# A change to a kernel

A Trainium2 kernel in raw Bass. Each change is traced through the code before it is run; then its result is given, and at the end why.

## The inputs

From the reference program:

~~~python
D_MODEL = 1024
BATCH = 1
SEQ = 256
DEPTH = 2
GRID_W = 64
CTX_LEN = 256
HEAD_DIM = 64
ROPE_THETA = 10000.0
NORM_EPS = 1e-6
Q_BLOCK = 128
A_HEADS = 8
A_KV_HEADS = 2
A_Q_W = A_HEADS * HEAD_DIM
A_KV_W = A_KV_HEADS * HEAD_DIM
B_HEADS = 8
B_Q_LORA = 384
B_KV_LORA = 256
B_NOPE = 64
B_ROPE = 32
B_V = 64
C_HEADS = 8
C_W = C_HEADS * HEAD_DIM
C_DECAY_LORA = 64
C_AAA_LORA = 64
C_GATE_LORA = 128
C_GN_EPS = 64e-5
D_HEADS = 8
D_W = D_HEADS * HEAD_DIM
NA_ROWS = 8
NA_COLS = 16
N_BRANCH = 4
BRANCH_W = 512
D_FF = 4 * D_MODEL
A_IN = A_Q_W + 2 * A_KV_W
B_IN = B_Q_LORA + B_KV_LORA + B_ROPE
C_IN = 3 * C_W + 2 * C_DECAY_LORA + 2 * C_AAA_LORA + C_GATE_LORA
D_IN = 3 * D_W
GATE_IN = N_BRANCH * D_MODEL
N_IN = A_IN + B_IN + C_IN + D_IN + GATE_IN
kernel_name = 'hybrid_prefix_flow_block'
~~~

The reference program's inputs, by name, type and shape:

~~~text
x: float32 [1, 256, 1024]
c: float32 [1, 1024]
ctx: float32 [1, 256, 1024]
c_ctx: float32 [1024]
w_ada: float32 [2, 1024, 6144]
b_ada: float32 [2, 6144]
g_norm1: float32 [2, 1024]
g_norm2: float32 [2, 1024]
w_in: float32 [2, 1024, 8992]
a_q_gain: float32 [2, 64]
a_k_gain: float32 [2, 64]
b_q_gain: float32 [2, 384]
b_kv_gain: float32 [2, 256]
b_w_q_up: float32 [2, 384, 768]
b_w_kv_up: float32 [2, 256, 1024]
c_mu: float32 [2, 1920]
c_w0: float32 [2, 2, 512]
c_w_decay: float32 [2, 2, 64, 512]
c_a0: float32 [2, 2, 512]
c_w_aaa: float32 [2, 2, 64, 512]
c_w_gate: float32 [2, 128, 512]
c_k_k: float32 [2, 512]
c_k_a: float32 [2, 512]
c_r_k: float32 [2, 8, 64]
c_gn_w: float32 [2, 512]
c_gn_b: float32 [2, 512]
d_rel_bias: float32 [2, 8, 15, 31]
w_branch: float32 [2, 4, 512, 1024]
w_out: float32 [2, 1024, 1024]
w_mlp1: float32 [2, 1024, 4096]
w_mlp2: float32 [2, 4096, 1024]
g_final: float32 [1024]
~~~

## The kernel

This version passes the check below. Parts that the changes do not touch are left out, as marked.

~~~python
import numpy as np
from contextlib import ExitStack
import concourse.bass as bass
from concourse import mybir
P = 128
D_MODEL, DEPTH = 1024, 2
CTX, SEQ = 256, 256
T = CTX + SEQ
KT = D_MODEL // P
D_FF = 4 * D_MODEL
HEADS, HD = 8, 64
PAIRS = HEADS // 2
B_QL, B_KVL, B_NOPE, B_ROPE = 384, 256, 64, 32
B_QD = B_NOPE + B_ROPE
# ... lines 15 to 28 left out
N_MERGE, N_OUT, N_UP, N_DOWN = 48, 8, 32, 32
N_PANELS = N_ADA + N_C + N_A + N_B + N_D + N_MERGE + N_OUT + N_UP + N_DOWN
P_ADA, P_C, P_A, P_B, P_D, P_MERGE, P_OUT, P_UP, P_DOWN = (
# ... lines 32 to 42 left out
G_ID, G_ONE, G_BLK, G_EPS = 0, P, 2 * P, 3 * P
# ... lines 44 to 157 left out
    tok = np.arange(SEQ)
    pos = (tok // GRID_W, tok % GRID_W)
    def rotary(base, width, perm, cos, sin):
        half = width // 4
# ... lines 162 to 177 left out
        before = (i < t_) if d == 0 else (i > t_)
        at = d * R_DIR
# ... lines 180 to 196 left out
class Stage:
    def __init__(self, name, steps, turns=None, **parts):
        self.name, self.steps, self.turns, self.parts, self.placed = name, steps, turns, parts, 0
def build(nc, x_t, c_cols, panels, vectors, small_b, small_c, bias_d, const_g, const_t, const_r, out_t):
# ... lines 201 to 211 left out
        def at(self, n):
            return self.base + n
    def sem(name, total=None):
        base = totals.get(name, 0)
        if total is not None:
            totals[name] = base + total
        return Sem(name, base if total is not None else 0)
    own = {}
    def link(e, instruction):
        step = own[id(e)]
        step[1] += 1
        instruction.then_inc(step[0], 1)
        e.wait_ge(step[0], step[1])
# ... lines 225 to 228 left out
        def take(self, e, n=None):
            n = self.filled if n is None else n
            self.filled = n + 1
            freed = self.free.at(max(n + 1 - len(self.banks), 0))
            if freed > 0:
                e.wait_ge(self.free.h, freed)
            return psum[:, self.banks[n % len(self.banks)], :]
        def arrived(self, e, n=None):
            n = self.emptied if n is None else n
            self.emptied = n + 1
            e.wait_ge(self.full.h, self.full.at(n + 1))
            return psum[:, self.banks[n % len(self.banks)], :]
# ... lines 241 to 253 left out
        def take(self, e, n):
            t = self.turn[n]
            if t >= 2:
                e.wait_ge(Turns.free[t % 2].h, t // 2)
            return psum[:, 6 + t % 2, :]
        def arrived(self, e, n):
            t = self.turn[n]
            e.wait_ge(Turns.full.h, t + 1)
            return psum[:, 6 + t % 2, :]
# ... lines 263 to 266 left out
    psum = ctx.enter_context(nc.psum_tensor("psum", [P, 8, 512], f32))
# ... lines 268 to 273 left out
    mod = sb("modulation", DEPTH * 48 * 2)[:, :].rearrange("p (l j s) -> p l j s", l=DEPTH, s=2)
# ... lines 275 to 279 left out
    norm_cols = sb("norm_cols", 8)
# ... lines 281 to 283 left out
    eps, gn_eps = gc[:, G_EPS:G_EPS + 1], gc[:, G_EPS + 1:G_EPS + 2]
# ... lines 285 to 297 left out
    def carver(at, end=None):
        pos = [at]
        def take(*shape):
            ap = carve(pos[0], *shape)
            n = 1
            for s in shape:
                n *= s
            pos[0] += n
            assert end is None or pos[0] <= end, (pos[0], end)
            return ap
        return take, pos
# ... lines 309 to 313 left out
        def take(self, l, at):
            n = len(self.order)
            self.order.append((l, at))
            return ring[:, n % SLOTS, :, :], panel_in[n % SLOTS], 16 * (n // SLOTS + 1)
    panel_in = [sem(f"panel_in_{s}") for s in range(SLOTS)]
    panels_begun = sem("panels_begun")
    early_in = [sem(f"early_in_{g}") for g in range(4)]
    early = carve(EARLY, 16, PANEL).rearrange("p n (k m) -> p n k m", k=KT)
    stream = Panels()
    def mm(out, lhsT, rhs, start, stop, check=False):
        return nc.tensor.matmul(out, lhsT, rhs, start=start, stop=stop, skip_group_check=check)
    def idle(n):
        for _ in range(n):
            yield
    def panel_fm(e, banks, l, at, src, tok, ready=None, n=None):
        ps = banks.take(e, n)
        w, slot_in, n_in = stream.take(l, at)
# ... lines 331 to 344 left out
        def wait(self, e, k):
            if k not in self.skipped:
                e.wait_ge(self.act.h, self.act.at(k + 1 - sum(t < k for t in self.skipped)))
            if k in self.tiles:
                e.wait_ge(self.dve.h, self.dve.at(self.tiles.index(k) + 1))
    def panel_tm(e, banks, l, at):
        ps = banks.take(e)
        w, slot_in, n_in = stream.take(l, at)
# ... lines 353 to 363 left out
    mod_ready = sem("mod_ready")
    def stage_start():
        silu_done, c_tanh, padded = sem("silu_done"), sem("c_tanh"), sem("c_padded")
        def pool(e):
            e.dma_start(csil[:, 0, :], c_cols).then_inc(c_in.h, 16)
            e.dma_start(gc[:, :], const_g).then_inc(small_in.h, 16)
            e.dma_start(vec[:, :, :], vectors.rearrange("l p n -> p l n")).then_inc(small_in.h, 16)
            nc.gpsimd.memset(csil_wide, 0.0).then_inc(padded.h, 1)
            yield
        def act(e):
            e.wait_ge(c_in.h, c_in.at(16))
            nc.scalar.activation(csil[:, 1, :], csil[:, 0, :], ACT.Tanh, scale=0.5).then_inc(c_tanh.h, 1)
            yield
# ... lines 377 to 392 left out
        def pe(e):
            e.wait_ge(silu_done.h, silu_done.at(1))
            e.wait_ge(small_in.h, small_in.at(32))
            yield
# ... lines 397 to 430 left out
        def act(e):
            for n, g in enumerate(groups):
                yield from idle(4 if late else 3)
                ps = rows.arrived(e, row_of(n))
                nc.scalar.activation(ada_rows[:, g % 2, :], ps[:, :P], ACT.Copy).then_inc(rows.freed(row_of(n)), 1)
                yield from idle(1 if late else 2)
# ... lines 437 to 458 left out
    def token_sums(bank, src, n, first):
        for tt in range(n // P):
            p = mm(psum[:, bank, 2 * tt:2 * tt + 2], src[:, tt * P:(tt + 1) * P], ones[:, 0:2], first and tt == 0, not first, check=True)
        return p
    def stage_squares(name, acc, bank, base):
        squared, added = sem(name + "_squared", KT), sem(name + "_added", KT - 2)
        def act(e):
            e.wait_ge(small_in.h, small_in.at(32))
            nc.scalar.activation(norm_cols[:, 0:1], eps, ACT.Sqrt)
            for k in range(KT):
                if k % 4 == 0:
                    e.wait_ge(x_in[k // 4].h, 16)
                nc.scalar.activation(h[:, k, :], x[:, k, :], ACT.Square).then_inc(squared.h, 1)
            yield
            yield
        def pe(e):
            yield
            e.wait_ge(added.h, added.at(KT - 2))
            token_sums(bank, acc, T, True)
            e.wait_ge(squared.h, squared.at(KT))
            token_sums(bank, h[:, KT - 1, :], T, False).then_inc(base.h, 1)
            yield
        def dve(e):
            for k in range(1, KT - 1):
                e.wait_ge(squared.h, squared.at(k + 1))
                if k > 1:
                    e.wait_ge(added.h, added.at(k - 1))
                nc.vector.tensor_tensor(acc, h[:, 0, :] if k == 1 else acc, h[:, k, :], ALU.add).then_inc(added.h, 1)
            yield
            yield
        return Stage(name, 2, pe=pe, act=act, dve=dve)
    def stage_scale(name, l, tok, bank, sums_full, final=False, share=None):
# ... lines 491 to 494 left out
        def act(e):
            e.wait_ge(sums_full.h, sums_full.at(1))
            nc.scalar.activation(cols, psum[:, bank, :2 * n // P], ACT.Sqrt, bias=eps, scale=1.0 / D_MODEL).then_inc(rooted.h, 1)
            yield
            yield
        def pe(e):
            yield
            e.wait_ge(inverted.h, inverted.at(1))
            for tt in range(n // P):
                p = mm(psum[:, bank, tt * P:(tt + 1) * P], norm_cols[:, 2 * tt:2 * tt + 1].broadcast_to([P, P]), ident, True, True)
            p.then_inc(spread_out.h, 1)
            yield
        def dve(e):
# ... lines 508 to 511 left out
            for k in range(KT):
# ... lines 513 to 517 left out
                if share and k in share[0].tiles:
                    ready, of, which = share
# ... lines 520 to 539 left out
    def stage_attention(kind, l, q_of, k_of, v_of, out, bias, prob, probT, begin):
# ... lines 541 to 550 left out
        def pe(e):
            for s in range(n_items + 3):
                if s < n_items:
                    g, qt = items[s]
                    t, half, nk = groups[g]
# ... lines 556 to 561 left out
                if s >= 3 and (s - 3) % 2 == 1:
                    n = s - 3
                    g = items[n][0]
                    t, half, nk = groups[g]
# ... lines 566 to 583 left out
        def dve(e):
            for s in range(n_items + 3):
                if s < n_items:
                    g, qt = items[s]
                    t, half, nk = groups[g]
# ... lines 589 to 605 left out
                if s >= 3 and (s - 3) % 2 == 1:
                    g = items[s - 3][0]
                    t, half, nk = groups[g]
# ... lines 609 to 636 left out
    def stage_a(l, at, ready, loadable, turned):
# ... lines 638 to 642 left out
        proj, sums, rots, vb = (Banks("a_" + n, b, t) for n, b, t in
                                (("proj", [0, 1, 2], 5), ("sums", [3], 5), ("rots", [4], 5), ("values", [5], 1)))
        squared, normed, rotated = sem("a_squared", 5), sem("a_normed", 5), sem("a_rotated", 5)
        def pool(e):
            e.wait_ge(loadable[0].h, loadable[0].at(loadable[1]))
            e.dma_start(consts, const_t).then_inc(consts_t_in.h, 16)
            yield from idle(50)
# ... lines 650 to 716 left out
    def stage_b(l, at, loadable):
# ... lines 718 to 727 left out
        ups = (("nope", 0), ("rope", 0), ("nope", 1), ("turn", 0), ("rope", 1), ("nope", 2), ("turn", 1), ("nope", 3))
        taken = {u: 11 + n for n, u in enumerate(ups)}
        groups = ((0, 3, B_QL, "b_q", nq), (3, 2, B_KVL, "b_kv", T))
        squared, normed, rotated, k_filled, added, inverted = (sem("b_" + n, t) for n, t in (
            ("squared", 5), ("normed", 5), ("rotated", 3), ("k_filled", 1), ("added", 1), ("inverted", 2)))
        width = [nq] * 3 + [T] * 3
        def pool(e):
            e.wait_ge(loadable[0].h, loadable[0].at(loadable[1]))
            e.dma_start(small, small_b[l]).then_inc(small_b_in.h, 16)
            yield from idle(15)
            e.wait_ge(squared.h, squared.at(2))
            nc.gpsimd.tensor_tensor(sq[:, 0, :nq], sq[:, 0, :nq], sq[:, 1, :nq], ALU.add).then_inc(added.h, 1)
            yield from idle(39)
            e.wait_ge(rotated.h, rotated.at(1))
            for hd in range(8):
                p = nc.gpsimd.tensor_copy(k[64:96, hd, :], kr[64:96, :])
            p.then_inc(k_filled.h, 1)
            yield from idle(15)
        def pe(e):
            def sums(g):
# ... lines 748 to 810 left out
        def act(e):
            def root(g):
                _, _, wide, _, nw = groups[g]
# ... lines 814 to 865 left out
        def dve(e):
# ... lines 867 to 870 left out
            def normalise(g):
                j0, n, _, gain, nw = groups[g]
# ... lines 873 to 897 left out
            for kind, j in ups:
                if kind == "turn":
# ... lines 900 to 902 left out
                    for i in range(4):
                        part = slice(32 * i, 32 * i + 32)
# ... lines 905 to 920 left out
        def pool(e):
            e.wait_ge(up_done[0].h, up_done[0].at(up_done[1]))
            e.dma_start(bias, bias_d[l].rearrange("a p h k -> p a h k")).then_inc(bias_in.h, 16)
            yield from idle(96)
        def pe(e):
            for j in range(8):
                yield from panel_fm(e, b, l, P_D + j, h, qw if j < 4 else full_row)
            for j in range(4):
                yield from panel_tm(e, b, l, P_D + 8 + j)
        def act(e):
            e.wait_ge(a_done[0].h, a_done[0].at(a_done[1]))
            for j in range(12):
                yield from idle(7)
                ps = b.arrived(e)
                if j < 4:
                    nc.scalar.activation(q[:, j, :], ps[:, :nq], ACT.Copy, scale=HD ** -0.5).then_inc(b.free.h, 1)
                elif j < 8:
                    nc.scalar.activation(k[:, j - 4, :], ps, ACT.Copy).then_inc(b.free.h, 1)
                else:
                    nc.scalar.activation(v[:, :, j - 8, :], ps.rearrange("p (a b) -> p a b", a=4), ACT.Copy).then_inc(b.free.h, 1)
                yield
# ... lines 942 to 946 left out
    def stage_branch(l, i, tok, src, y, gate, part, src_ready=None):
        n = tok.stop - tok.start
        place = MERGE_ORDER.index(i)
# ... lines 950 to 953 left out
        def pe(e):
            for mp in range(KT // 2):
                for g in range(2):
                    yield from panel_fm(e, turns, l, P_MERGE + 12 * place + 3 * mp + g, h, tok, n=gate_of(2 * mp + g))
                w, slot_in, n_in = stream.take(l, P_MERGE + 12 * place + 3 * mp + 2)
# ... lines 959 to 970 left out
        def act(e):
            for mp in range(KT // 2):
                for g in range(2):
                    yield from idle(7)
                    m = 2 * mp + g
                    ps = turns.arrived(e, gate_of(m))
                    if m >= 2:
                        turns.wait_freed(e, prod_of(m - 2))
                    nc.scalar.activation(gate[:, g, :n], ps[:, :n], ACT.Tanh, scale=0.5).then_inc(turns.freed(gate_of(m)), 1)
                    yield
                yield from idle(8)
# ... lines 982 to 1001 left out
    def stage_c(l, at, panels_of, v_read=None, loadable=None):
        pad, kept_part = at["c_pad"], at["c_kept"]
        first = n_mixed[0]
# ... lines 1005 to 1010 left out
        two = lambda a: a.rearrange("p (s t) -> p s t", s=2)
        def pool(e):
            if lora:
                e.wait_ge(loadable[0].h, loadable[0].at(loadable[1]))
                e.dma_start(at["c_small"], small_c[l]).then_inc(rwkv_in.h, 16)
                e.dma_start(at["c_consts"], const_r).then_inc(rwkv_in.h, 16)
                nc.gpsimd.memset(pad.rearrange("p a s t -> p (a s t)"), 0.0).then_inc(borders.h, 1)
            yield from idle(steps)
        def pe(e):
            for n, (j, _) in enumerate(panels_of):
                yield from panel_fm(e, turns, l, P_C + j, h, mid if lat_only(j) else full_row, n=n)
            yield from idle(2 * lora)
# ... lines 1023 to 1070 left out
    def stage_pair(l, ft, at, z, lora, n_z, lora_ready, attended=None):
# ... lines 1072 to 1100 left out
        half = (slice(0, 64), slice(64, 128))
# ... lines 1102 to 1104 left out
        both = lambda a: a.unsqueeze(1).broadcast_to([P, 2, T])
# ... lines 1106 to 1173 left out
        def prep_act(e):
# ... lines 1175 to 1184 left out
            nc.scalar.activation(norms[0], psum[:, 3, 0:8], ACT.Sqrt).then_inc(s_root.h, 1)
# ... lines 1186 to 1208 left out
        def prep_dve(e):
# ... lines 1210 to 1235 left out
            nc.vector.tensor_tensor(dl_i[:, 4:7, 1], mid_d[:, 1, 7:4:-1], mid_d[:, 1, 6:3:-1], ALU.add).then_inc(s_dl.h, 1)
            yield
            nc.vector.tensor_tensor(L3, L3, mid_d.unsqueeze(3).broadcast_to([P, 2, NCH, CHUNK]), ALU.subtract).then_inc(s_mid.h, 1)
# ... lines 1239 to 1265 left out
            nc.vector.tensor_tensor(kssum, ka[:, 0, :], ka[:, 1, :], ALU.add).then_inc(s_kak.h, 1)
# ... lines 1267 to 1405 left out
        def core_act(e):
# ... lines 1407 to 1421 left out
            for j in range(1, LEVELS):
                bb = 2 if j % 2 else 0
                e.wait_ge(b_full.h, b_full.at(j))
                nc.scalar.activation(B[:, :, :T // 2], psum[:, bb:bb + 2, :T // 2], ACT.Copy).then_inc(b_copied.h, 1)
# ... lines 1426 to 1438 left out
            for n in range(2):
                e.wait_ge(pu_full.h, pu_full.at(n + 1))
                nc.scalar.activation(flat4(pu[:, 0, 4 * n:4 * n + 4]), psum[:, 2 * n, :], ACT.Copy)
                nc.scalar.activation(flat4(pu[half[1], 1, 4 * n:4 * n + 4]), psum[half[0], 2 * n + 1, :], ACT.Copy).then_inc(pu_copied.h, 1)
# ... lines 1443 to 1460 left out
        def core_dve(e):
# ... lines 1462 to 1496 left out
            for n in range(2):
                e.wait_ge(pu_full.h, pu_full.at(n + 1))
                nc.vector.tensor_copy(flat4(pu[half[0], 1, 4 * n:4 * n + 4]), psum[half[1], 2 * n + 1, :]).then_inc(pu_crossed.h, 1)
            yield
            pieces = lambda n: psum[:, 2 * n:2 * n + 2, :].rearrange("p d (c a t) -> p d c a t", c=4, a=2)
            for n in range(2):
                e.wait_ge(gq_full.h, gq_full.at(n + 1))
                part = slice(4 * n, 4 * n + 4)
# ... lines 1505 to 1525 left out
        core = Stage(f"core{l}{ft}", RAW + LEVEL_STEPS + JOIN + SCAN, pe=core_pe, act=core_act, dve=core_dve, pool=core_pool)
# ... lines 1527 to 1543 left out
        def close_act(e):
            e.wait_ge(y_full.h, y_full.at(1))
            nc.scalar.activation(y, psum[:, 4, rows], ACT.Copy).then_inc(y_copied.h, 1)
# ... lines 1547 to 1549 left out
            nc.scalar.activation(sq[:, :n_y], y, ACT.Square).then_inc(s_ysq.h, 1)
            yield
            e.wait_ge(s_var.h, s_var.at(1))
            nc.scalar.activation(norms[1][:, :n_y // CHUNK], psum[:, 4, 0:n_y // CHUNK], ACT.Sqrt, bias=gn_eps, scale=1.0 / HD).then_inc(s_std.h, 1)
            yield
            yield from idle(CLOSE - 4)
        def close_dve(e):
            e.wait_ge(y_copied.h, y_copied.at(1))
            nc.vector.tensor_tensor(y, y, psum[:, 5, rows], ALU.add).then_inc(y_sum.h, 1)
            yield
            e.wait_ge(s_mean.h, s_mean.at(1))
            nc.vector.scalar_tensor_tensor(y, psum[:, 4, :n_y], -1.0 / HD, y, ALU.mult, ALU.add).then_inc(s_cent.h, 1)
# ... lines 1562 to 1581 left out
    def residual(e, outs, m, l, scale, tok, done):
# ... lines 1583 to 1587 left out
        p.then_inc(outs.free.h, 1)
    def stage_out(l, tok, y, summed, reloaded, scanned, acc):
        n = tok.stop - tok.start
        outs = Banks("outs", [4, 5], KT)
        squared, added, sums_full = sem("out_squared", KT), sem("out_added", KT - 2), sem("norm_sums", 1)
        def sum_up(e):
            e.wait_ge(added.h, added.at(KT - 2))
            token_sums(6, acc[:, :n], n, True)
            e.wait_ge(squared.h, squared.at(KT))
            token_sums(6, h[:, KT - 1, tok], n, False).then_inc(sums_full.h, 1)
        def add(e, k):
            e.wait_ge(squared.h, squared.at(k + 1))
            if k > 1:
                e.wait_ge(added.h, added.at(k - 1))
            nc.vector.tensor_tensor(acc[:, :n], h[:, 0, tok] if k == 1 else acc[:, :n], h[:, k, tok], ALU.add).then_inc(added.h, 1)
        def pool(e):
            if reloaded is not None:
                e.wait_ge(scanned.h, scanned.at(1))
                e.dma_start(x, x_t.rearrange("(k p) t -> p k t", p=P)).then_inc(reloaded.h, 16)
            yield from idle(8 * KT + 1)
        def pe(e):
            for m in range(KT):
                ps = outs.take(e)
                w, slot_in, n_in = stream.take(l, P_OUT + m)
                e.wait_ge(slot_in.h, n_in)
                for k in range(KT):
# ... lines 1614 to 1616 left out
                    if k == 0:
                        p.then_inc(panels_begun.h, 1)
                    if k == KT - 1:
                        p.then_inc(outs.full.h, 1)
# ... lines 1621 to 1623 left out
        def act(e):
            nc.scalar.activation(norm_cols[:, 0:1], eps, ACT.Sqrt)
            for m in range(KT):
                yield from idle(7)
                e.wait_ge(outs.free.h, outs.free.at(m + 1))
                nc.scalar.activation(h[:, m, tok], x[:, m, tok], ACT.Square).then_inc(squared.h, 1)
                yield
            yield
        def dve(e):
            if reloaded is not None:
                e.wait_ge(reloaded.h, 16)
            e.wait_ge(mod_ready.h, mod_ready.at(4 * l + 2))
            for m in range(KT):
                yield from idle(7)
                if m >= 2:
                    add(e, m - 1)
                residual(e, outs, m, l, lambda m, s: half_gate[:, l, m, s:s + 1], tok, None)
                yield
            yield
# ... lines 1643 to 1650 stand in the diff
            e.wait_ge(squared.h, squared.at(KT))
            token_sums(6, h[:, KT - 1, tok], n, False).then_inc(sums_full.h, 1)
        def add(e, k):
            e.wait_ge(squared.h, squared.at(k + 1))
            if k > 1:
                e.wait_ge(added.h, added.at(k - 1))
            nc.vector.tensor_tensor(acc[:, :n], h[:, 0, tok] if k == 1 else acc[:, :n], h[:, k, tok], ALU.add).then_inc(added.h, 1)
        def pe(e):
            for j in range(N_UP):
                yield from panel_fm(e, ups, l, P_UP + j, h, tok, ready if j == 0 else None)
            for m in range(KT):
                ps = outs.take(e)
                for q in range(4):
                    w, slot_in, n_in = stream.take(l, P_DOWN + 4 * m + q)
                    e.wait_ge(slot_in.h, n_in)
                    for k in range(KT):
                        if m == 0:
                            e.wait_ge(hid_ready.h, hid_ready.at(8 * q + k + 1))
                        p = mm(ps[:, :n], w[:, k, :], hid[:, 8 * q + k, :n], q == 0 and k == 0, q == 3 and k == 7)
                        if k == 0:
                            p.then_inc(panels_begun.h, 1)
                p.then_inc(outs.full.h, 1)
# ... lines 1673 to 1675 left out
        def act(e):
            for j in range(N_UP):
                yield from idle(7)
                ps = ups.arrived(e)
                if j >= 2:
                    e.wait_ge(hid_ready.h, hid_ready.at(j - 1))
                nc.scalar.activation(relu[:, j % 2, :n], ps[:, :n], ACT.Relu).then_inc(ups.free.h, 1)
                yield
            for m in range(KT):
                e.wait_ge(outs.free.h, outs.free.at(m + 1))
                nc.scalar.activation(h[:, m, tok], x[:, m, tok], ACT.Square).then_inc(squared.h, 1)
                yield
            yield
        def dve(e):
            for j in range(N_UP):
                yield from idle(7)
                e.wait_ge(ups.free.h, ups.free.at(j + 1))
                r = relu[:, j % 2, :n]
                nc.vector.tensor_tensor(hid[:, j, :n], r, r, ALU.mult).then_inc(hid_ready.h, 1)
                yield
            e.wait_ge(mod_ready.h, mod_ready.at(4 * l + 4))
            for m in range(KT):
                if m >= 2:
                    add(e, m - 1)
                residual(e, outs, m, l, lambda m, s: mod[:, l, 40 + m, s:s + 1], tok, None)
# ... lines 1701 to 1706 stand in the diff
        if stage.turns is not None:
            for step in range(stage.placed, stage.placed + n):
                stage.turns.passed(step)
        stage.placed += n
        if n:
            plan.append((stage, n))
        return n
    def barrier():
        plan.append((None, 0))
    def fill(atoms, n):
        while n > 0 and atoms:
            done = place(atoms[0][0], min(n, atoms[0][1]))
# ... lines 1719 to 1728 left out
    def layout(l):
        ow = T if l < DEPTH - 1 else SEQ
        at = {}
        take, pos = carver(KT * T)
# ... lines 1733 to 1736 left out
        take, pos = carver(one)
# ... lines 1738 to 1742 left out
        if l < DEPTH - 1:
            early, _ = carver(0, KT * T)
            lora, _ = carver(KT * T, KT * T + 12 * T)
            side, _ = carver(KT * T + 20 * T, KT * T + 28 * T)
            late, _ = carver(0, KT * T)
            at["d_q"], at["d_k"] = late(4, T), late(4, T)
            at["d_v"] = carve(KT * T + 20 * T, 4, 4, P)
        else:
            start = pos[0]
            early, pos = carver(start)
            lora, _ = carver(KT * T, KT * T + KT * ow + 4 * ow)
            side = early
            late, _ = carver(start)
# ... lines 1756 to 1760 left out
        late_lora = lora if l < DEPTH - 1 else early
# ... lines 1762 to 1767 left out
        if l < DEPTH - 1:
            places = [(0, KT * T, ("p_bk", "p_ar0")), (KT * T + KT * ow + 4 * ow, one, ("p_ar1",)),
                      (one, ARENA, [n for n in names if n not in ("p_bk", "p_ar0", "p_ar1")])]
        else:
            b_k, prob, t_consts = one + 8192, one + N_SB + 8 * ow + 8 * T + 4 * 512, start - N_TC - 2 * SEQ
            late_end = start + 4 * ow + 4 * T + 4 * 512
            places = [(one, b_k, ("p_bk", "p_ar0", "p_ar1", "p_X", "p_kk", "p_rs")),
                      (b_k, prob, ("c_rkv", "c_pad", "p_cols", "p_nrm")),
                      (prob, t_consts, ("p_m13", "p_vt", "p_bm", "p_kt")),
                      (t_consts, start, ("c_small",)),
                      (start, late_end, ("p_kssum", "p_lw", "p_Le")),
                      (late_end, ARENA, ("c_consts", "c_lora", "c_kept"))]
        for begin, end, group in places:
            take, _ = carver(begin, end)
# ... lines 1782 to 1788 stand in the diff
    rstd0 = carve(KT * T, T)
    place(stage_start())
    squares = stage_squares("x", rstd0, 0, start_sums)
    first = stage_ada(0, range(0, 4), ROW3, TURN3)
    place(squares, 1)
    place(first, 5)
    place(squares)
    stage, scaled = stage_scale("norm1_0", 0, full_row, 0, start_sums)
    place(stage, 1)
    place(first, 5)
    place(stage)
    place(first)
    ready = Ready("norm", (), ())
    stage = stage_modulate("norm1_0", 0, 0, full_row, scaled, ready)
    place(stage)
    loadable = (mod_ready, 1)
    def layer(l, ready, loadable, behind):
        tok = full_row if l < DEPTH - 1 else mid
        at = layout(l)
        off = tok.start
        stage, begin_a = stage_a(l, at, ready, loadable, [s.parts["turned"] for s in behind])
# ... lines 1810 to 1814 left out
        for _ in range(2):
# ... lines 1816 to 1818 left out
        att, a_done, _ = stage_attention("A", l, lambda t, i, qt: at["a_q"][64 * i:64 * i + 64, t, qt * P - off:(qt + 1) * P - off],
# ... lines 1820 to 1822 left out
        rest = [whole(b_stage)]
        weave(att, rest, [2 if l < DEPTH - 1 else 3] * att.steps)
        fill(rest, 1000)
        att, b_done, _ = stage_attention("B", l, lambda t, i, qt: at["b_q"][:B_QD, 2 * t + i, qt * P - off:(qt + 1) * P - off],
# ... lines 1827 to 1830 left out
        rest = [whole(d_stage)]
        weave(att, rest, [5] * att.steps)
        fill(rest, 1000)
        att, _, d_done = stage_attention("D", l, lambda t, i, qt: at["d_q"][64 * i:64 * i + 64, t, qt * P - off:(qt + 1) * P - off],
# ... lines 1835 to 1840 left out
        merge, _ = stage_branch(l, 0, tok, at["o_a"], at["y"], at["gate"], at["part"])
        lora_stage, _, lora_ready = stage_c(l, at, lora_panels, loadable=b_done)
        first_stage, n_z, _ = stage_c(l, at, panels_of(0))
        if l < DEPTH - 1:
            rest = [whole(merge)]
            weave(att, rest, [5] * att.steps)
            fill(rest, 1000)
            barrier()
            place(lora_stage)
            place(first_stage)
            attended = None
        else:
            rest = [whole(lora_stage), whole(first_stage)]
            weave(att, rest, [5] * att.steps)
            fill(rest, 1000)
            attended = d_done
        pairs, projected = [], [None]
        for p in range(PAIRS):
            if p:
                stage, n_z, _ = stage_c(l, at, panels_of(p), pairs[p - 2][4] if p > 1 else None)
# ... lines 1861 to 1867 stand in the diff
            for mp in range(KT // 2):
                for n in range(3):
# ... lines 1870 to 1876 stand in the diff
        if group:
            others.append([group.pop(), 1])
        others.insert(0, whole(projected[1]))
        weave(pairs[0][0], others, [2 if l < DEPTH - 1 else 3] * PREP)
        assert projected[1].placed == projected[1].steps
        total = sum(n for _, n in others) + 8 * 6
        given = 0
        for p in range(PAIRS):
            prep, core, close = pairs[p][:3]
            share = total * (p + 1) // PAIRS - given
            given += share
            if 0 < p < PAIRS - 1:
                others.insert(1 if others[0][1] < 8 else 0, whole(projected[p + 1]))
            for tick, n in enumerate(spread(share, CORE_FILL)):
# ... lines 1891 to 1893 left out
                if p < PAIRS - 1 and tick > RAW + LEVEL_STEPS:
                    while projected[p + 1].placed < projected[p + 1].steps:
                        fill(others, 1)
                    place(pairs[p + 1][0], 1 if tick == RAW + LEVEL_STEPS + 1 else 2)
                fill(others, n)
        scanned, closed = pairs[-1][3], pairs[-1][5]
        stage, summed = stage_branch(l, 2, tok, at["o_c"], at["y"], at["gate"], at["part"], closed)
        others.append([stage, 16])
        weave(pairs[-1][2], others, [2] * CLOSE)
        fill(others, 1000)
        place(stage)
        stage, sums = stage_out(l, tok, at["y"], summed, x_again if l == 0 else None, scanned, at["rstd"])
# ... lines 1906 to 1912 stand in the diff
        place(norm)
        for stage in behind:
# ... lines 1915 to 1930 stand in the diff
            place(norm)
            place(behind[0], 3)
            norm = stage_modulate("norm1_1", 1, 0, full_row, scaled, ready)
        else:
            behind = []
            norm, ready = stage_scale("final", l, tok, 6, sums, final=True)
        place(norm)
        return ready, loadable, behind
    behind = []
    for l in range(DEPTH):
        ready, loadable, behind = layer(l, ready, loadable, behind)
    stage_end = sem("stage_end")
    ENGINES = 4
    n_barriers = sum(s is None for s, _ in plan)
    def run(eng, key):
        own[id(eng)] = [sem(key + "_steps").h, 0]
        programs, ended, n_end = {}, {}, 0
        for stage, n in plan:
            if stage is None:
# ... lines 1950 to 1960 left out
    with ctx, nc.Block() as block:
        @block.tensor
        def _(eng):
            run(eng, "pe")
        @block.scalar
        def _(eng):
            run(eng, "act")
        @block.vector
        def _(eng):
            run(eng, "dve")
        @block.gpsimd
        def _(eng):
            run(eng, "pool")
        @block.sync
        def _(eng):
# ... lines 1976 to 1979 left out
            for n, (l, i) in enumerate(stream.order):
                slot = n % SLOTS
                if n >= SLOTS:
                    eng.wait_ge(panels_begun.h, n - SLOTS + 2)
                eng.dma_start(ring[:, slot, :, :], panels[l, i].rearrange("p (k m) -> p k m", k=KT)).then_inc(panel_in[slot].h, 16)
            for k in range(KT):
                eng.wait_ge(ready.h, ready.at(k + 1))
                eng.dma_start(out_t[k * P:(k + 1) * P, :], h[:, k, mid]).then_inc(sem("stored").h, 16)
            eng.wait_ge(sem("stored").h, 16 * KT)
# ... lines 1989 to 2012 left out
~~~

## The check

Each version is built for the chip and then run in the instruction-level simulator with its race detector on. The run must end, and the outputs must be finite and agree with the reference within bounds. A version can fail by a data race, a semaphore race, a deadlock, NaN or inf, wrong values, a read of memory that it has not written, or a refusal by the build. The simulator fills memory that was never written with NaN and refuses most reads of bytes that still belong to an earlier tile. The race detector takes semaphore waits and drains, with what follows from them, as order. Queue order serves between TensorE's matmuls and transposes, except in the row-tile case below; on another engine it does not order a compute instruction's write after an earlier compute instruction's read, whatever the distance. It also counts as data races, when nothing orders them, two engines on one PSUM bank and 32-partition quadrant, reads included; two matmuls from different row tiles of one tiling mode into one bank and quadrant; and two Pool instructions in which different Q7 cores both read or both write the same 16 partitions, the cores being counted from each operand's start partition. A wait on an engine's compute instruction covers its earlier compute instructions. Most reads of SBUF or PSUM bytes last written under another tensor's name are refused, padding included.

## Change 1, to the kernel above

~~~diff
--- before.py
+++ after.py
@@ -1643,8 +1643,8 @@
         return Stage(f"out{l}", 8 * KT + 1, pe=pe, act=act, dve=dve, pool=pool), sums_full
     def stage_mlp(l, tok, hid, relu, ready, acc):
         n = tok.stop - tok.start
-        ups, outs = Banks("mlp_ups", [0, 1, 2], N_UP), Banks("mlp_outs", [4, 5], KT)
-        hid_ready, squared, added, sums_full = sem("mlp_hidden", N_UP), sem("mlp_squared", KT), sem("mlp_added", KT - 2), sem("norm_sums", 1)
+        ups, outs = Banks("mlp_ups", [0, 1, 2], N_UP), Banks("outs", [4, 5], KT)
+        hid_ready, squared, added, sums_full = sem("mlp_hidden", N_UP), sem("out_squared", KT), sem("out_added", KT - 2), sem("norm_sums", 1)
         def sum_up(e):
             e.wait_ge(added.h, added.at(KT - 2))
             token_sums(6, acc[:, :n], n, True)
@@ -1701,6 +1701,233 @@
                 yield
             yield
         return Stage(f"mlp{l}", 8 * N_UP + KT + 1, pe=pe, act=act, dve=dve), sums_full, (outs.full, KT)
+    def stage_mlp7(l, tok, at, ready, closed):
+        n = tok.stop - tok.start
+        half = n // 2
+        left, right = slice(tok.start, tok.start + half), slice(tok.start + half, tok.stop)
+        hid, hx, wx, cx, acc = (at[a] for a in ("hid7", "hx", "wx", "cx", "rstd"))
+        NU, ND = N_UP // 2, KT // 2
+        inputs, weights, m1_done, hid_ready = (sem("mlp7_" + a, t) for a, t in (
+            ("inputs", 5), ("weights", 10 * NU), ("m1_done", 2 * NU), ("hidden", NU)))
+        m3_full, m4_full, m6_full, m3_copied, m67_copied, emptied = (sem("mlp7_" + a, NU + ND) for a in (
+            "m3_full", "m4_full", "m6_full", "m3_copied", "m67_copied", "emptied"))
+        residual_done, squared, added, sums_full = sem("mlp7_residual", ND), sem("out_squared", KT), sem("out_added", KT - 2), sem("norm_sums", 1)
+        loaded = {}
+        tile_of = lambda u: (u // 4, u % 4)
+        acc_of = lambda u: u if u < NU else NU + (u - NU) // 4
+        opens = lambda u: u < NU or u % 4 == 0
+        closes = lambda u: u < NU or u % 4 == 3
+        last_of = lambda v: v if v < NU else NU + 4 * (v - NU) + 3
+        def bank(v, b):
+            return psum[:, 3 * (v % 2) + b, :2 * half]
+        def quarters(v):
+            return psum[:, 3 * (v % 2):3 * (v % 2) + 2, :2 * half].rearrange("p b (a t) -> p b a t", a=2)
+        def m1_bank(v):
+            return psum[:, 6, 256 * (v % 2):256 * (v % 2) + half]
+        def pe(e):
+            def load(u):
+                q, r = tile_of(u)
+                first, second = (P_UP + 8 * q + r, P_UP + 8 * q + 4 + r) if u < NU else \
+                    (P_DOWN + 8 * (q - 4) + r, P_DOWN + 8 * (q - 4) + 4 + r)
+                loaded[u] = (stream.take(l, first), stream.take(l, second))
+            def right_side(u, part):
+                if u >= NU:
+                    return lambda k: hid[:, 4 * (u % 4) + k, part, :]
+                return (lambda k: h[:, k, left], lambda k: h[:, k, right], lambda k: h[:, 4 + k, left], lambda k: h[:, 4 + k, right],
+                        lambda k: hx[:, 0, k, :], lambda k: hx[:, 1, k, :], lambda k: hx[:, 2, k, :])[part]
+            def product(u, out, lhs, part, opening, ready_of=None, begins=False):
+                rhs = right_side(u, part)
+                for k in range(4):
+                    if ready_of is not None:
+                        ready_of(k)
+                    p = mm(out, lhs(k), rhs(k), opening and k == 0, closes(u) and k == 3, check=True)
+                    if begins and k == 0:
+                        p.then_inc(panels_begun.h, 1)
+                return p
+            def m2(u):
+                v, w = acc_of(u), wx[:, u % 2, 1]
+                ready_of = None
+                if u == 0:
+                    ready_of = lambda k: ready.wait(e, k)
+                elif v == NU:
+                    ready_of = lambda k: e.wait_ge(hid_ready.h, hid_ready.at(4 * (u % 4) + k + 1))
+                product(u, bank(v, 0)[:, half:], lambda k: w[:, k, :], 0, opens(u), ready_of)
+            def m5(u):
+                v, w = acc_of(u), wx[:, u % 2, 2]
+                ready_of = (lambda k: ready.wait(e, 4 + k)) if u == 0 else None
+                product(u, bank(v, 1)[:, :half], lambda k: w[:, k, :], 3, opens(u), ready_of)
+            def rest(u, at_weights):
+                v = acc_of(u)
+                (w1, _, _), (w2, _, _) = loaded[u]
+                e.wait_ge(weights.h, weights.at(at_weights))
+                if u == 0:
+                    e.wait_ge(inputs.h, inputs.at(3))
+                p = product(u, bank(v, 0)[:, :half], lambda k: w1[:, k, :], 1, False, begins=True)
+                if closes(u):
+                    p.then_inc(m3_full.h, 1)
+                yield
+                product(u, bank(v, 2)[:, :half], lambda k: w1[:, 4 + k, :], 6, opens(u))
+                yield
+                e.wait_ge(weights.h, weights.at(at_weights + 2))
+                if u == 0:
+                    e.wait_ge(inputs.h, inputs.at(4))
+                p = product(u, bank(v, 1)[:, half:], lambda k: w2[:, 4 + k, :], 2, False, begins=True)
+                if closes(u):
+                    p.then_inc(m4_full.h, 1)
+                yield
+                p = product(u, bank(v, 2)[:, half:], lambda k: w2[:, k, :], 5, False)
+                if closes(u):
+                    p.then_inc(m6_full.h, 1)
+                yield
+                if u == 0:
+                    e.wait_ge(inputs.h, inputs.at(5))
+                if opens(u) and v:
+                    e.wait_ge(emptied.h, emptied.at(v))
+                product(u, m1_bank(v), lambda k: wx[:, u % 2, 0, k, :], 4, opens(u)).then_inc(m1_done.h, 1)
+                yield
+            for u in range(2):
+                load(u)
+            for u in range(2):
+                e.wait_ge(weights.h, weights.at(1 + u))
+                m2(u)
+                yield
+            for u in range(2):
+                e.wait_ge(weights.h, weights.at(3 + u))
+                m5(u)
+                yield
+            for u in range(2):
+                yield from rest(u, 5 + 3 * u)
+            for u in range(2, 2 * NU):
+                load(u)
+                if opens(u):
+                    e.wait_ge(emptied.h, emptied.at(acc_of(u) - 1))
+                e.wait_ge(weights.h, weights.at(5 * u + 1))
+                m2(u)
+                yield
+                e.wait_ge(weights.h, weights.at(5 * u + 2))
+                m5(u)
+                yield
+                yield from rest(u, 5 * u + 3)
+            e.wait_ge(added.h, added.at(KT - 2))
+            token_sums(6, acc[:, :n], n, True)
+            e.wait_ge(squared.h, squared.at(KT))
+            token_sums(6, h[:, KT - 1, tok], n, False).then_inc(sums_full.h, 1)
+            yield
+        def pool(e):
+            def parts(u):
+                (w1, _, _), (w2, _, _) = loaded[u]
+                return w1[:, 0:4, :], w1[:, 4:8, :], w2[:, 0:4, :], w2[:, 4:8, :], wx[:, u % 2]
+            def arrived(u):
+                for _, slot_in, n_in in loaded[u]:
+                    e.wait_ge(slot_in.h, n_in)
+            def sum_2(u):
+                a11, a12, a21, a22, w = parts(u)
+                nc.gpsimd.tensor_tensor(w[:, 1], a21, a22, ALU.add).then_inc(weights.h, 1)
+            def sum_5(u):
+                a11, a12, a21, a22, w = parts(u)
+                nc.gpsimd.tensor_tensor(w[:, 2], a11, a12, ALU.add).then_inc(weights.h, 1)
+            def others(u):
+                a11, a12, a21, a22, w = parts(u)
+                nc.gpsimd.tensor_tensor(a12, a12, a22, ALU.subtract).then_inc(weights.h, 1)
+                nc.gpsimd.tensor_tensor(a21, a21, a11, ALU.subtract).then_inc(weights.h, 1)
+                nc.gpsimd.tensor_tensor(w[:, 0], a11, a22, ALU.add).then_inc(weights.h, 1)
+            e.wait_ge(closed.h, closed.at(1))
+            for u in range(2):
+                arrived(u)
+                sum_2(u)
+            for u in range(2):
+                sum_5(u)
+            for u in range(2):
+                others(u)
+            for u in range(2, 2 * NU):
+                arrived(u)
+                e.wait_ge(m1_done.h, m1_done.at(u - 1))
+                sum_2(u)
+                sum_5(u)
+                others(u)
+            yield from idle(14 * NU + 1)
+        def target(v):
+            c = hid[:, v, 0:4, :] if v < NU else cx[:, (v - NU) % 2, 0:4, :]
+            spare = hid[:, v, 4:6, :] if v < NU else cx[:, (v - NU) % 2, 4:6, :]
+            return c, spare
+        def act(e):
+            nc.scalar.activation(norm_cols[:, 0:1], eps, ACT.Sqrt)
+            for u in range(2 * NU):
+                yield from idle(6)
+                v = acc_of(u)
+                if closes(u):
+                    c, spare = target(v)
+                    e.wait_ge(m3_full.h, m3_full.at(v + 1))
+                    nc.scalar.activation(spare.rearrange("p a t -> p (a t)"), bank(v, 0), ACT.Copy).then_inc(m3_copied.h, 1)
+                    e.wait_ge(m6_full.h, m6_full.at(v + 1))
+                    nc.scalar.activation(c[:, ::3, :], bank(v, 2).rearrange("p (a t) -> p a t", a=2), ACT.Copy).then_inc(m67_copied.h, 1)
+                    if v >= NU:
+                        e.wait_ge(residual_done.h, residual_done.at(v - NU + 1))
+                        for m in (2 * (v - NU), 2 * (v - NU) + 1):
+                            nc.scalar.activation(h[:, m, tok], x[:, m, tok], ACT.Square).then_inc(squared.h, 1)
+                yield
+            yield
+        def dve(e):
+            def emptying(v):
+                c, spare = target(v)
+                e.wait_ge(m3_copied.h, m3_copied.at(v + 1))
+                e.wait_ge(m4_full.h, m4_full.at(v + 1))
+                nc.vector.tensor_tensor(c[:, 1:3, :], spare, bank(v, 1).rearrange("p (a t) -> p a t", a=2), ALU.add)
+                e.wait_ge(m67_copied.h, m67_copied.at(v + 1))
+                four = quarters(v)
+                outer = c[:, ::3, :]
+                m43 = four.rearrange("p b a t -> p (b a) t")[:, 3::-3, :]
+                m52 = four.rearrange("p b a t -> p (b a) t")[:, 2:0:-1, :]
+                link(e, nc.vector.tensor_tensor(outer, outer, m43, ALU.add))
+                link(e, nc.vector.tensor_tensor(outer, outer, m52, ALU.subtract))
+                e.wait_ge(m1_done.h, m1_done.at(last_of(v) + 1))
+                nc.vector.tensor_tensor(outer, outer, m1_bank(v).unsqueeze(1).broadcast_to([P, 2, half]), ALU.add).then_inc(emptied.h, 1)
+                e.wait_ge(emptied.h, emptied.at(v + 1))
+            b11, b12, b21, b22 = h[:, 0:4, left], h[:, 0:4, right], h[:, 4:8, left], h[:, 4:8, right]
+            for k in range(4):
+                ready.wait(e, k)
+            nc.vector.tensor_tensor(hx[:, 1], b11, b12, ALU.add).then_inc(inputs.h, 1)
+            for k in range(4, 8):
+                ready.wait(e, k)
+            nc.vector.tensor_tensor(hx[:, 2], b21, b22, ALU.add).then_inc(inputs.h, 1)
+            e.wait_ge(inputs.h, inputs.at(2))
+            nc.vector.tensor_tensor(b12, b12, b22, ALU.subtract).then_inc(inputs.h, 1)
+            nc.vector.tensor_tensor(b21, b21, b11, ALU.subtract).then_inc(inputs.h, 1)
+            nc.vector.tensor_tensor(hx[:, 0], b11, b22, ALU.add).then_inc(inputs.h, 1)
+            for u in range(NU):
+                yield from idle(6)
+                emptying(u)
+                s = hid[:, u]
+                flat = s[:, 0:4, :].rearrange("p a t -> p (a t)")
+                link(e, nc.vector.scalar_tensor_tensor(flat, flat, 0.0, flat, ALU.max, ALU.mult))
+                two = s[:, 0:4, :].rearrange("p (a b) t -> p a b t", a=2)
+                nc.vector.tensor_tensor(s[:, 5:7, :], two[:, :, 0, :], two[:, :, 1, :], ALU.add)
+                link(e, nc.vector.tensor_tensor(s[:, 4, :], s[:, 0, :], s[:, 3, :], ALU.add))
+                nc.vector.tensor_tensor(s[:, 1:3, :], s[:, 1:3, :], s[:, 3::-3, :], ALU.subtract).then_inc(hid_ready.h, 1)
+                yield
+            e.wait_ge(mod_ready.h, mod_ready.at(4 * l + 4))
+            def residual_of(m, s, c):
+                return nc.vector.scalar_tensor_tensor(x[:, m, (left, right)[s]], c, mod[:, l, 40 + m, s:s + 1], x[:, m, (left, right)[s]],
+                                                      ALU.mult, ALU.add)
+            def add(k):
+                e.wait_ge(squared.h, squared.at(k + 1))
+                if k > 1:
+                    e.wait_ge(added.h, added.at(k - 1))
+                nc.vector.tensor_tensor(acc[:, :n], h[:, 0, tok] if k == 1 else acc[:, :n], h[:, k, tok], ALU.add).then_inc(added.h, 1)
+            for mp in range(ND):
+                yield from idle(27)
+                emptying(NU + mp)
+                c = cx[:, mp % 2]
+                residual_of(2 * mp, 0, c[:, 0, :])
+                residual_of(2 * mp, 1, c[:, 1, :])
+                residual_of(2 * mp + 1, 0, c[:, 2, :])
+                residual_of(2 * mp + 1, 1, c[:, 3, :]).then_inc(residual_done.h, 1)
+                for k in (2 * mp, 2 * mp + 1):
+                    if 0 < k < KT - 1:
+                        add(k)
+                yield
+            yield
+        return Stage(f"mlp{l}", 14 * NU + 1, pe=pe, act=act, dve=dve, pool=pool), sums_full, (residual_done, ND)
     plan = []
     def place(stage, steps=None):
         n = stage.steps - stage.placed if steps is None else min(steps, stage.steps - stage.placed)
@@ -1782,7 +2009,13 @@
             for n in group:
                 at[n] = take(*names[n])
         take, _ = carver(one)
-        at["hid"], at["relu"], at["rstd"] = take(32, ow), take(2, ow), take(T)
+        if l < DEPTH - 1:
+            take, _ = carver(KT * T)
+            at["hid7"], at["hx"], at["wx"] = take(16, 7, ow // 2), take(3, 4, ow // 2), take(2, 3, 4, P)
+            at["rstd"] = take(T)
+            at["cx"] = at["hx"].rearrange("p a k t -> p (a k t)").rearrange("p (b a t) -> p b a t", b=2, a=6)
+        else:
+            at["hid"], at["relu"], at["rstd"] = take(32, ow), take(2, ow), take(T)
         return at
     ROW3, TURN3 = ("row3", [7, 6]), ("turn3", [3])
     start_sums, x_again = sem("norm_sums", 1), sem("x_again")
@@ -1861,7 +2094,7 @@
                 projected.append(stage)
             r, k, v = rkv(p)
             pairs.append(stage_pair(l, p, at, (r, k, v), at["c_lora"], n_z, lora_ready, attended if p == 0 else None))
-        modulation = [[a, g] for a, g in [(0, g) for g in range(4, 12)] + [(1, g) for g in range(8)]] if l == 0 else []
+        modulation = [[a, g] for a, g in [(0, g) for g in range(4, 12)] + [(1, g) for g in range(9)]] if l == 0 else []
         others, group = [], []
         for i in (1, 3) if l < DEPTH - 1 else (0, 1, 3):
             stage = stage_branch(l, i, tok, at["o_" + "abcd"[i]], at["y"], at["gate"], at["part"])[0] if i else merge
@@ -1870,7 +2103,7 @@
                     others.append([stage, 8])
                     if group:
                         others.append([group.pop(), 1])
-                    if modulation and n:
+                    if modulation and (n or len(others) == 1):
                         a, g = modulation.pop(0)
                         group.append(stage_ada(a, [g]))
                         others.append([group[0], 4])
@@ -1906,7 +2139,7 @@
         place(stage)
         def late_group(g, bank):
             return stage_ada(1, [g], (f"row_{bank}", [bank]), (f"turn_{bank}", [bank]), late=True)
-        behind = [late_group(8 if l == 0 else 11, 7)]
+        behind = [late_group(9 if l == 0 else 11, 7)]
         place(behind[0], 1)
         ready = Ready("norm", (0, 3, 6) if l == 0 else (3, 6), () if l == 0 else (3, 6))
         norm, scaled = stage_scale(f"norm2_{l}", l, tok, 6, sums, share=(ready, l, 1))
@@ -1915,16 +2148,17 @@
             place(stage, 4 - stage.placed)
         norm = stage_modulate(f"norm2_{l}", l, 1, tok, scaled, ready)
         place(norm)
-        stage, sums, loadable = stage_mlp(l, tok, at["hid"], at["relu"], ready, at["rstd"])
-        place(stage, 12)
+        if l == 0:
+            stage, sums, loadable = stage_mlp7(l, tok, at, ready, closed)
+            place(stage, 14)
+        else:
+            stage, sums, loadable = stage_mlp(l, tok, at["hid"], at["relu"], ready, at["rstd"])
+            place(stage, 12)
         for late in behind:
             place(late)
-        if l == 0:
-            place(stage, 12)
-            place(late_group(9, 3))
         place(stage)
         if l == 0:
-            behind = [late_group(10, 3)]
+            behind = [late_group(10, 7)]
             place(behind[0], 1)
             ready = Ready("norm", (0, 3, 6), ())
             norm, scaled = stage_scale("norm1_1", 1, full_row, 6, sums, share=(ready, 1, 0))
~~~

### Trace

1. The diff, hunk by hunk.
 - `stage_mlp`: the names become `"outs"`, `"out_squared"` and `"out_added"`; the banks stay [4, 5].
 - New `stage_mlp7`: seven products over halves of 256 tokens. PSUM banks are 3*(v%2)+0..2 and 6. Buffers are `hid7`, `hx`, `wx`, `cx`, `rstd`; there are new `mlp7_*` semaphores, and ring panels are altered in place by Pool.
 - `layout`: for l = 0 the arena is carved from KT*T = 4096.
 - `modulation`: `range(9)`, one more group.
 - Placement condition: `(n or len(others) == 1)`.
 - Late group 9 goes on bank 7 and the mlp7 placement has 14 steps first; the bank 3 late group goes away, and group 10 moves to bank 7.

2. Do shared names make old counts meet new waits? `sem(name, total)` returns the old total as base. `out_squared` starts at 0 for out0, 8 for mlp7, 16 for out1 and 24 for mlp1. `outs` starts at 0, 8 and 16. `take` at n = 0 waits for the base, so all earlier frees are in. The increments come from one engine each. Closed by `self.free.at(...)`.

3. Algebra. Parts 0 to 6 are B11, B12−B22, B21−B11, B22, B11+B22, B11+B12, B21+B22. Bank 0 holds [M3, M2], bank 1 [M5, M4], bank 2 [M7, M6]. The spare plus bank 1 gives M3+M5 and M2+M4. `outer` starts as M7, M6; `[3::-3]` picks indices 3, 0 (M4, M3), and `[2:0:-1]` picks 2, 1 (M5, M2), subtracted; M1 is then added. All four blocks are correct. `flat` gives max(c,0)*c, the squared relu.

4. Accumulation flags. M2 opens bank 0 with start, and M3 follows without it into the other columns. The Trainium skill's PSUM page says a start clears the bits of the whole bank and that a later group with clear bits overwrites. M5 then M4, and M7 then M6, have the same form. For v = 16, units 16..19 open only at 16. M1 has bank 6, alternating at column 256; its start comes after `emptied.at(v)`, so the previous M1 is already read.

5. PSUM sharing. ACT copies bank 0 after `m3_full`, when PE goes on to banks 2 and 1. DVE reads bank 1 after `m4_full` while ACT may read bank 2. DVE touches bank 0 only after `m67_copied`. PE reopens v's banks after `emptied.at(v - 1)`, which covers v−2. At v = 2 that is one emptying, v = 0. At the end, `added.at(6)` lies behind emptying 19, so `token_sums(6, ...)` is ordered after the read of bank 6.

6. Counts. `weights`: units 0 and 1 give 1, 2 (sum_2), 3, 4 (sum_5), 5..7 and 8..10. `rest` waits 5 then 7, and 8 then 10. Unit 2 gives 11..15, and PE waits 11, 12, 13, 15. Unit 31 ends at 160 = 10*NU. `m1_done` for v = 19 is waited at 32, its total. Steps: PE 14 + 30*7 + 1 = 225; ACT 32*7 + 1; DVE 112 + 112 + 1; Pool 225. All match 14*16+1.

7. Ring release. `panels_begun` rises at the first matmul of M3 (w1) and M4 (w2). When w2 begins, M3 and M7 have been issued and TensorE keeps order; when the next w1 begins, M4 and M6 have. Pool's reads for a unit are behind `weights.at(at_weights + 2)`. Reloading is ordered. Units 0 and 1 need four slots at once; SLOTS stands in a left-out line.

8. Pool on the panels, instruction by instruction. For u = 2: `tensor_tensor(w[:, 1], a21, a22)`, then `tensor_tensor(w[:, 2], a11, a12)`, then `tensor_tensor(a12, a12, a22, ALU.subtract)`, then `tensor_tensor(a21, a21, a11, ...)`. The third writes a12, which the second reads; the fourth writes a21, which the first reads. Is there a wait between? Besides `closed.at(1)` at the start, the only Pool waits are `arrived(u)` and `m1_done.at(u - 1)`, both before the first of these. Each instruction increments `weights`, but Pool never waits on `weights`.
 For u = 0 the order is sum_2(0), sum_2(1), sum_5(0), sum_5(1), others(0). Only `arrived(1)` falls between sum_2(0) and the write of a21, and it waits for a DMA that does not depend on sum_2(0). Nothing follows sum_5(0) but sum_5(1) before the write of a12(0).

9. Might queue order on Pool suffice? The check states that on an engine other than TensorE queue order does not order a write after an earlier read, whatever the distance. The Trainium skill's GPSIMD page says a core starts instruction N+1 once its own share of N is done, so real bytes per core may come out right, but the detector counts only waits and drains. The DVE side of the same stage does wait: `e.wait_ge(inputs.h, inputs.at(2))` precedes the overwriting of b12 and b21. Pool has no counterpart. PE's wait on `weights` does not feed back before the write. The pair stands unordered on every schedule.

10. DVE and ACT neighbours. In `emptying`, the unlinked first addition is covered by the following `link`. The read of s1, s2 into s[5:7] is covered by the link on s[4] before s[1:3] is overwritten. ACT reaches cx of mp+2 after its own `residual_done` wait at mp. `cx` aliases `hx`, whose last reader is unit 15; m3_full(17) comes behind it on PE.

11. Arena. hid7 takes 16*7*256 = 28672 elements, hx 3072, wx 3072 and rstd 512, so the end is 4096 + 35328 = 39424. ARENA and the dtype are left out, so the fit cannot be formed. `wx` is written by Pool after `closed`; hx and hid7 are written after the norm. Where layer 1's `consts` lie against the moved `rstd` is not shown.

12. Modulation. Slots in the merge loop were 2 of 3 over 4*2, so 16; the first slot now counts, giving 17 for 17 groups. Group 9, begun before norm2 and ended within mlp7, and group 10, both on bank 7, touch none of mlp7's banks 0..6.

13. Weighing. The arithmetic, flags, counts and bank handover hold. The fault that the printed lines show is Pool overwriting a12 and a21 after its own unawaited reads, met at unit 0 of layer 0's MLP and certain under the stated rule. The unseen arena limit and constants placement are lesser risks. The expected result is a data race report on a ring panel.

Verdict before the run: it fails with a data race (chance of passing: 24 in 100).

### Result

The version passed the check. It also gave the right result on a Trainium2 chip.

## Why change 1 passed

A near version failed with a data race:

~~~text
PsumBankConflict: PSUM bank conflict (core 0): PE WRITE(psum) and the earlier DVE READ(psum) both use PSUM bank 6, partitions 0-31, and nothing orders them: the earlier instruction is DVE instruction #930 and engine PE is only synchronized with DVE instructions through #926.
Prior Instruction I-17523 : DVE TensorTensor wait:S[mlp7_m1_done]>=1 out=[dt.float32@arena_set+4096:[[41288, 128], [768, 2], [1, 256]]] in=[dt.float32@arena_set+4096:[[41288, 128], [768, 2], [1, 256]], dt.float32@psum_set+3072:[[4096, 128], [0, 2], [1, 256]]] op=AluOpType.add  update:S[mlp7_emptied]++1
[cut]
~~~

From that version to this one:

~~~diff
--- before.py
+++ after.py
@@ -1782,4 +1782,6 @@
                 if u == 0:
                     e.wait_ge(inputs.h, inputs.at(5))
+                if opens(u) and v:
+                    e.wait_ge(emptied.h, emptied.at(v))
                 product(u, m1_bank(v), lambda k: wx[:, u % 2, 0, k, :], 4, opens(u)).then_inc(m1_done.h, 1)
                 yield
~~~

The tightest handover is PSUM bank 6. `m1_bank(v)` alternates between columns 0 and 256, so M1 of unit 1 avoids the columns that DVE reads for unit 0, but not their bank.

What keeps it right is `if opens(u) and v:` with `e.wait_ge(emptied.h, emptied.at(v))`. It makes PE wait for the final addition of `emptying(v - 1)`. The wait before `m2(u)` uses `emptied.at(acc_of(u) - 1)`, which reaches only v−2 and is absent for units 0 and 1.

The near version lacks those two lines. Its message names a DVE read at `psum_set+3072`, which is 6*512, with `mlp7_m1_done>=1` and `mlp7_emptied`: the M1 addition of v = 0. PE was synchronized only through #926, likely the fifth `inputs` addition, four DVE instructions before #930 (one of the three between them is a subtraction). The PE write is likely M1 of unit 1.

The bank-and-quadrant rule comes from the check and the message. The Trainium skill's PSUM page says disjoint columns of one bank still collide; the near version on a chip is not run.

The added wait closes no cycle: `emptying(v - 1)` needs only products issued earlier on PE.

Pool's in-place differences also passed. Every operand there spans all partitions from 0, so each Q7 core overwrites only partitions that it read itself; that keeps out the check's clause on different cores, but it does not order the write after the earlier read.

The trace in hindsight. Step 9 went wrong. Step 8 found no wait between the reads in `sum_2` and `sum_5` and the writes `tensor_tensor(a12, a12, a22, ALU.subtract)` and `tensor_tensor(a21, a21, a11, ALU.subtract)`; that observation is right. Step 9 then called the pair a certain race.

It took the check's general sentence on queue order, which holds for Pool too, as making a report of this pair certain. All these operands start at partition 0, so the same core does the read and the later write. The check's Pool clause speaks of different cores; it comes beside the general sentence and does not narrow it. The pass shows no report for the pair, not that it is ordered; which detector rule lets it through is not printed.

Step 13 repeats the error. Step 4 had closed the real risk correctly: it put both column halves in bank 6 and named the wait on `emptied.at(v)`, though it did not say that disjoint columns of one bank still collide. The counts in steps 6 and 12 recount correctly. In step 11 the sum 39424 holds; the message later prints an arena row of 41288.

To carry over. When accumulators alternate between column halves of one PSUM bank, check that the next matmul waits for the read of the immediately preceding half, not of the one before it. For a Pool overwrite after a Pool read, do not count on queue order, whichever Q7 cores touch the partitions: give it a wait or an explicit drain.
